# A change to a kernel

A Trainium2 kernel in Tile for eight cores. Each change is traced through the code before it is run; then its result is given, and at the end why.

## The inputs

From the reference program:

~~~python
D_MODEL = 1024
BATCH = 1
SEQ = 2048
DEPTH = 1
N_MEM = 256
GLA_HEADS = 4
GLA_DK = D_MODEL // 16
GLA_DV = D_MODEL // 8
GLA_RANK = 16
GLA_GATE_NORM = 16.0
GLA_CHUNK = 64
SB_HEADS = 4
SB_DH = D_MODEL // 16
SB_BLOCK = 128
SB_GROUPS = 8
MEM_HEADS = 4
MEM_DH = D_MODEL // 16
GLA_QK_W = GLA_HEADS * GLA_DK
GLA_V_W = GLA_HEADS * GLA_DV
SB_W = SB_HEADS * SB_DH
MEM_W = MEM_HEADS * MEM_DH
D_MIX = GLA_V_W + SB_W + MEM_W
SPLIT_NAMES = ("gla_q", "gla_k", "gla_v", "gla_gate", "gla_alpha",
               "sb_q", "sb_k", "sb_v", "sb_gate", "mem_q", "mem_gate")
SPLIT_SIZES = (GLA_QK_W, GLA_QK_W, GLA_V_W, GLA_V_W, GLA_RANK,
               SB_W, SB_W, SB_W, SB_W, MEM_W, MEM_W)
D_IN = 3088
ALPHA = (2.0 * DEPTH) ** 0.25
BETA = (8.0 * DEPTH) ** -0.25
LN_EPS = 1e-5
RMS_EPS = 1e-6
kernel_name = "gla_stickbreaking_memxattn_deepnorm_hybrid"
_drawn_inputs = setup_float32
def setup_float32(seed: int = 0) -> dict:
    key = jax.random.key(0)
    ks = jax.random.split(key, 10)
    x = jax.random.normal(ks[0], (BATCH, SEQ, D_MODEL), jnp.float32)
    mem = jax.random.normal(ks[1], (BATCH, N_MEM, D_MODEL), jnp.float32)
    col_scale = np.full((D_IN,), D_MODEL ** -0.5, np.float32)
    off = 0
    for name, n in zip(SPLIT_NAMES, SPLIT_SIZES):
        if name in ("gla_v", "sb_v"):
            col_scale[off:off + n] *= BETA
        off += n
    w_in = jax.random.normal(ks[2], (DEPTH, D_MODEL, D_IN), jnp.float32) * jnp.asarray(col_scale)
    w_alpha2 = jax.random.normal(ks[3], (DEPTH, GLA_RANK, GLA_QK_W), jnp.float32) * GLA_RANK ** -0.5
    b_alpha = 0.1 * jax.random.normal(ks[4], (DEPTH, GLA_QK_W), jnp.float32)
    gla_norm_w = 1.0 + 0.02 * jax.random.normal(ks[5], (DEPTH, GLA_DV), jnp.float32)
    mkv_scale = np.concatenate([np.full((MEM_W,), D_MODEL ** -0.5, np.float32),
                                np.full((MEM_W,), D_MODEL ** -0.5 * BETA, np.float32)])
    w_mem_kv = jax.random.normal(ks[6], (DEPTH, D_MODEL, 2 * MEM_W), jnp.float32) * jnp.asarray(mkv_scale)
    w_out = jax.random.normal(ks[7], (DEPTH, D_MIX, D_MODEL), jnp.float32) * (D_MIX ** -0.5 * BETA)
    ln_g = 1.0 + 0.02 * jax.random.normal(ks[8], (DEPTH, D_MODEL), jnp.float32)
    ln_b = 0.02 * jax.random.normal(ks[9], (DEPTH, D_MODEL), jnp.float32)
    return {"x": x, "mem": mem, "w_in": w_in, "w_alpha2": w_alpha2, "b_alpha": b_alpha,
            "gla_norm_w": gla_norm_w, "w_mem_kv": w_mem_kv, "w_out": w_out,
            "ln_g": ln_g, "ln_b": ln_b}
def setup_float32(seed=0):
    import zlib
    import numpy as np
    out = dict(_drawn_inputs(seed))
    spreads = {}
    factors = {'mem': 6.657,
     'b_alpha': 6.255,
     'gla_norm_w': 43.02,
     'w_mem_kv': 5.744,
     'ln_g': 8.984,
     'ln_b': 8.555}
    for name, (base, spread) in spreads.items():
        noise = np.random.default_rng([zlib.crc32(name.encode()), seed]).standard_normal(out[name].shape)
        drawn = base * np.exp(spread * noise) if base else spread * noise
        out[name] = __import__('jax').numpy.asarray(drawn.astype(out[name].dtype))
    for name, factor in factors.items():
        out[name] = (out[name] * factor).astype(out[name].dtype)
    return out
def setup_inputs():
    return {k: jnp.asarray(v).astype(jnp.bfloat16) for k, v in setup_float32(0).items()}
~~~

## The kernel

This version passes the check below.

~~~python
import numpy as np
import ml_dtypes
import concourse.bass as bass
import concourse.tile as tile
from concourse import mybir
from concourse.libnrt import PhysicalAddress, get_dma_mask_from_physical, logical_to_physical_core_id
BF = mybir.dt.bfloat16
F32 = mybir.dt.float32
AF = mybir.ActivationFunctionType
OP = mybir.AluOpType
AX = mybir.AxisListType
GROUPS = [list(range(8))]
ALPHA = 2.0 ** 0.25
LN_EPS = 1e-5
RMS_EPS = 1e-6
NARM = 512
ECLAMP = 2.35e17
def input_shard_spec():
    return {}
def _tables():
    bf = ml_dtypes.bfloat16
    k = np.arange(128)[:, None]
    j = np.arange(128)[None, :]
    ident = (k == j).astype(np.float32)
    incl = (k >= j).astype(np.float32)
    comp = (k < j).astype(np.float32)
    rms = np.full((128, 128), 1.0 / 128.0, np.float32)
    tri64 = ((k % 64) <= np.arange(64)[None, :]).astype(np.float32)
    cb = np.concatenate([ident, incl, comp, rms, tri64], axis=1).astype(bf)
    tri = (k < j).astype(np.float32)
    one = np.ones((128, 128), np.float32)
    zero = np.zeros((128, 128), np.float32)
    pm = np.stack([np.concatenate([zero, tri], 1), np.concatenate([tri, one], 1)]).astype(bf)
    cf = np.zeros((2, 128, 8), np.float32)
    cf[:, :64, 0] = 1.0 / 16.0
    cf[:, 64:, 0] = -1.0 / 16.0
    cf[:, :64, 1] = np.log(0.125)
    cf[:, 64:, 2] = 1.0
    cf[1, :, 3] = 1.0
    cf[:, :, 4] = RMS_EPS
    cf[:, :, 5] = LN_EPS
    return cb, pm, cf
def kernel(tc, ins, outs):
    nc = tc.nc
    POOL = mybir.EngineType.Pool
    out = outs[0]
    cb_np, pm_np, cf_np = _tables()
    cb_d = nc.inline_tensor(cb_np, name="cb_tab")
    pm_d = nc.inline_tensor(pm_np, name="pm_tab")
    cf_d = nc.inline_tensor(cf_np, name="cf_tab")
    pid = nc.partition_id()
    par = pid % 2
    hd = pid // 2
    x3 = ins["x"].rearrange("o (b s r) c -> (o s) r b c", s=2, r=128)
    w_in = ins["w_in"][0].rearrange("(kt p) c -> p kt c", p=128)
    with (
        tc.sbuf_pool(name="c", bufs=1) as cp,
        tc.sbuf_pool(name="wk", bufs=1) as wp,
        tc.psum_pool(name="ps", bufs=4) as pp,
        tc.psum_pool(name="psz", bufs=1) as pz,
        tc.psum_pool(name="psr", bufs=1) as pr,
    ):
        nc.scalar.preload_act_table_set("natural_log_exp_and_others")
        cb = cp.tile([128, 576], BF, name="cb")
        cf = cp.tile([128, 8], F32, name="cf")
        pm = cp.tile([128, 2, 128], BF, name="pm")
        xr = cp.tile([128, 8, 1024], BF, name="xr", tag="big")
        wT1 = cp.tile([128, 8, 128], BF, name="wT1")
        wT2 = cp.tile([128, 8, 128], BF, name="wT2")
        wT3 = cp.tile([128, 8, 128], BF, name="wT3")
        wT4 = cp.tile([128, 8, 128], BF, name="wT4")
        wT5 = cp.tile([128, 8, 128], BF, name="wT5")
        wR = cp.tile([128, 8, 192], BF, name="wR")
        wkv = cp.tile([128, 8, 128], BF, name="wkv", tag="w0")
        memr = cp.tile([128, 2, 1024], BF, name="memr", tag="m0")
        wout = cp.tile([128, 8, 1024], BF, name="wout")
        wa2 = cp.tile([128, 128], BF, name="wa2")
        nwb = cp.tile([128, 1], BF, name="nwb")
        lngb = cp.tile([128, 2, 1024], BF, name="lngb")
        xres = [cp.tile([128, 1024], BF, name=f"xres{g}") for g in range(2)]
        zt = cp.tile([128, 512], BF, name="zt")
        nc.vector.memset(zt[:], 0.0)
        zero128 = zt[:, 0:128]
        warm = pp.tile([128, 512], F32, name="warm", tag="ps")
        for i in range(14):
            nc.tensor.matmul(warm[:], zero128, zt[:], start=True, stop=True)
        nc.vector.memset(wT5[:, :, 64:128], 0.0)
        nc.vector.memset(wa2[:], 0.0)
        rmask_t = cp.tile([128, 8, 64], F32, name="rmask")
        nc.vector.memset(rmask_t[:], 1.0)
        nc.vector.memset(rmask_t[:, :, 0:1], 0.0)
        def wl(eng, dst, base, n):
            eng.dma_start(out=dst, in_=w_in[:, :, bass.ds(base + hd * n, n)])
        def xl(i):
            nc.sync.dma_start(
                out=xr[:, 2 * i:2 * i + 2, :],
                in_=x3[bass.ds(par, 1), :, 2 * i:2 * i + 2, :].rearrange("s r b c -> (s r) b c"),
            )
        nc.scalar.dma_start(out=cb[:], in_=cb_d[:])
        xl(0)
        wl(nc.scalar, wT1[:, :, 0:64], 1552, 64)
        wl(nc.scalar, wT1[:, :, 64:128], 1808, 64)
        xl(1)
        wl(nc.scalar, wR[:, :, 0:64], 2064, 64)
        wl(nc.sync, wR[:, :, 64:192], 512, 128)
        xl(2)
        xl(3)
        wl(nc.sync, wT5[:, :, 0:64], 2576, 64)
        nc.sync.dma_start(out=wT5[:, :, 64:80], in_=w_in[:, :, 1536:1552])
        nc.gpsimd.dma_start(out=pm[:], in_=pm_d[bass.ds(par, 1), :, :].rearrange("s p (a c) -> (s p) a c", a=2))
        nc.gpsimd.dma_start(out=cf[:], in_=cf_d[bass.ds(par, 1), :, :].rearrange("s p c -> (s p) c"))
        for e in range(2):
            nc.gpsimd.dma_start(
                out=wa2[64:80, e * 64:e * 64 + 64], in_=ins["w_alpha2"][0][:, bass.ds(hd * 64, 64)]
            )
            nc.gpsimd.dma_start(
                out=wa2[96:97, e * 64:e * 64 + 64], in_=ins["b_alpha"][0:1, bass.ds(hd * 64, 64)]
            )
        nc.gpsimd.dma_start(out=nwb[:], in_=ins["gla_norm_w"][0].rearrange("(p o) -> p o", o=1))
        def loads_b():
            wl(nc.sync, wT4[:, :, 0:64], 2320, 64)
            wl(nc.sync, wT4[:, :, 64:128], 2832, 64)
            nc.sync.dma_start(out=memr[:], in_=ins["mem"][0].rearrange("(t p) c -> p t c", p=128))
            wkv_v = ins["w_mem_kv"][0].rearrange("(kt p) c -> p kt c", p=128)
            for e in range(2):
                nc.sync.dma_start(
                    out=wkv[:, :, e * 64:e * 64 + 64], in_=wkv_v[:, :, bass.ds(e * 256 + hd * 64, 64)]
                )
            wl(nc.sync, wT3[:], 1024, 128)
            wl(nc.sync, wT2[:, :, 0:64], 0, 64)
            wl(nc.sync, wT2[:, :, 64:128], 256, 64)
        def loads_c():
            wo = ins["w_out"][0]
            wouv = wout[:].rearrange("p (h t) c -> p h t c", t=2)
            nc.sync.dma_start(out=wouv[0:64, :, 1, :], in_=wo[512:768, :].rearrange("(h p) c -> p h c", p=64))
            nc.sync.dma_start(out=wouv[64:128, :, 1, :], in_=wo[768:1024, :].rearrange("(h p) c -> p h c", p=64))
            nc.sync.dma_start(out=wouv[:, :, 0, :], in_=wo[0:512, :].rearrange("(h p) c -> p h c", p=128))
            for g in range(2):
                xg = ins["x"][0][g * 1024:g * 1024 + 1024, :].rearrange("(a s j e) c -> s e a j c", a=4, s=2, j=16,
                                                                        e=8)
                for e in range(2):
                    nc.sync.dma_start(out=xres[g][e * 64:e * 64 + 64, :],
                                      in_=xg[e, bass.ds(pid, 1), :, :, :].rearrange("e a j c -> (e a) j c"))
            nc.sync.dma_start(out=lngb[:, 0, :], in_=ins["ln_g"][0:1, :].broadcast_to([128, 1024]))
            nc.sync.dma_start(out=lngb[:, 1, :], in_=ins["ln_b"][0:1, :].broadcast_to([128, 1024]))
        ident = cb[:, 0:128]
        incl = cb[:, 128:256]
        comp = cb[:, 256:384]
        rmsm = cb[:, 384:512]
        tri64 = cb[:, 512:576]
        sgn = cf[:, 0:1]
        lnq = cf[:, 1:2]
        indk = cf[:, 2:3]
        sv = cf[:, 3:4]
        reps = cf[:, 4:5]
        leps = cf[:, 5:6]
        rmask = rmask_t[:].rearrange("p a b -> p (a b)")
        xTt = cp.tile([128, 2, 8, 512], BF, name="xT", tag="bigT")
        xT = [xTt[:, i] for i in range(2)]
        qk = [cp.tile([128, 512], BF, name=f"qk{i}") for i in range(2)]
        vown = [cp.tile([128, 4, 128], BF, name=f"vown{i}") for i in range(2)]
        gv = [cp.tile([128, 4, 128], BF, name=f"gv{i}") for i in range(2)]
        kall = [cp.tile([128, 2, 512], BF, name=f"kall{i}") for i in range(2)]
        vall = [cp.tile([128, 2, 4, 128], BF, name=f"vall{i}") for i in range(2)]
        mqa = [cp.tile([128, 512], BF, name=f"mqa{i}") for i in range(2)]
        gg = [cp.tile([128, 512], BF, name=f"gg{i}") for i in range(2)]
        sg = [cp.tile([128, 512], BF, name=f"sg{i}") for i in range(2)]
        AT = [cp.tile([128, 4, 128], BF, name=f"AT{i}") for i in range(2)]
        kda = [cp.tile([128, 4, 128], BF, name=f"kda{i}") for i in range(2)]
        kdb = [cp.tile([128, 4, 128], BF, name=f"kdb{i}") for i in range(2)]
        ks = [cp.tile([128, 512], BF, name=f"ks{i}") for i in range(2)]
        qk1 = [cp.tile([128, 512], BF, name=f"qk1{i}") for i in range(2)]
        UDown = [cp.tile([64, 516], F32, name=f"UDown{i}") for i in range(2)]
        UDall = [cp.tile([64, 2, 516], F32, name=f"UDall{i}") for i in range(2)]
        Ua = [cp.tile([64, 4, 128], F32, name=f"Ua{i}") for i in range(2)]
        dch = [cp.tile([64, 4, 2], F32, name=f"dch{i}") for i in range(2)]
        Sp = [cp.tile([64, 5, 128], F32, name=f"Sp{i}") for i in range(2)]
        Sa = [cp.tile([128, 4, 128], BF, name=f"Sa{i}") for i in range(2)]
        Sb = [cp.tile([128, 4, 128], BF, name=f"Sb{i}") for i in range(2)]
        kmT = cp.tile([128, 256], BF, name="kmT")
        vm = cp.tile([128, 2, 128], BF, name="vm")
        memT = cp.tile([128, 8, 256], BF, name="memT", tag="m1")
        mix = [[cp.tile([128, 8, 64], BF, name=f"mix{i}_{t}") for t in range(2)] for i in range(2)]
        mrx = [[cp.tile([128, 512], BF, name=f"mrx{i}_{t}") for t in range(2)] for i in range(2)]
        fout = [cp.tile([128, 1024], BF, name=f"fout{i}") for i in range(2)]
        for i in range(2):
            eng = nc.vector if i == 0 else nc.gpsimd
            for t in (vown[i][:, :, 64:128], kall[i][64:128, :, :], AT[i][:], kda[i][:], kdb[i][:],
                      ks[i][64:128, :], Sa[i][64:128], Sb[i][64:128]):
                eng.memset(t, 0.0)
            nc.gpsimd.memset(mqa[i][96:128, :], 0.0)
            nc.gpsimd.memset(mqa[i][96:97, :], 1.0)
        nc.gpsimd.memset(kmT[64:128, :], 0.0)
        nc.gpsimd.memset(vm[:, :, 0:64], 0.0)
        nc.gpsimd.memset(Sp[0][:, 0, :], 0.0)
        def psb():
            return pp.tile([128, 512], F32, name="ps", tag="ps")
        def psb16(shape):
            return pp.tile(shape, BF, name="ps16", tag="ps")
        def target(arm, r):
            ph = logical_to_physical_core_id(arm.logical - arm.logical % 8 + r, arm.node_id_4)
            pa = PhysicalAddress.from_phys(ph, node_id=arm.node_id_4)
            return dict(pid=pa.pnc, routing_id=pa.rid, dma_engine_mask=get_dma_mask_from_physical(int(arm) % 128, ph))
        ecount = [0]
        def evac(out_ap, in_ap):
            ecount[0] += 1
            if ecount[0] % 2:
                nc.vector.tensor_copy(out_ap, in_ap)
            else:
                nc.scalar.copy(out_ap, in_ap)
        def x_transposes(hf):
            for b in range(4):
                ps = psb16([128, 8, 128])
                for kt in range(8):
                    nc.tensor.transpose(ps[:, kt, :], xr[:, hf * 4 + b, kt * 128:kt * 128 + 128], ident)
                evac(xT[hf][:, :, b * 128:b * 128 + 128], ps[:])
        def projT(w, hf):
            ps = psb()
            for kt in range(8):
                nc.tensor.matmul(ps[:], w[:, kt, :], xT[hf][:, kt, :], start=kt == 0, stop=kt == 7)
                if kt % 2 and kt < 7:
                    yield
            return ps
        def proj_qk(hf):
            ps = yield from projT(wT1, hf)
            nc.vector.tensor_copy(qk[hf][:], ps[:])
        def proj_v(hf):
            for b2 in range(2):
                ps = pp.tile([128, 2, 192], F32, name="psv", tag="ps")
                for b in range(2):
                    blk = b2 * 2 + b
                    for kt in range(8):
                        nc.tensor.matmul(ps[:, b, :], xT[hf][:, kt, blk * 128:blk * 128 + 128], wR[:, kt, :],
                                         start=kt == 0, stop=kt == 7)
                nc.vector.tensor_copy(vown[hf][:, b2 * 2:b2 * 2 + 2, 0:64], ps[:, :, 0:64])
                nc.scalar.copy(gv[hf][:, b2 * 2:b2 * 2 + 2, :], ps[:, :, 64:192])
        def pair_exchange(pairs, n):
            with tc.collective(replica_groups=GROUPS, shared_outs=[d[:] for d, _ in pairs], sems=1,
                               alternate_barrier_sems=True) as cc:
                (rv,) = cc.sems
                for arm in tc.SwitchCoreId([POOL], n=NARM):
                    r = arm.logical % 8
                    for dst in (r, r ^ 1):
                        t = target(arm, dst)
                        for dt, src in pairs:
                            np_ = src.shape[0]
                            d = dt[0:np_, r % 2]
                            cc.remote_dma(d, src, remote_sem=rv, **t)
                cc.wait_inc(rv, 16 * 2 * len(pairs), acquire=[d[:] for d, _ in pairs])
        def kv_exchange(hf):
            pair_exchange([(kall[hf], qk[hf][64:128, :]), (vall[hf], vown[hf][:])], 2)
        def proj_mqa(hf):
            ps = yield from projT(wT5, hf)
            nc.scalar.copy(mqa[hf][0:96, :], ps[0:96, :])
            yield
        def gate(w, hf, dst):
            ps = yield from projT(w, hf)
            t = wp.tile([128, 512], F32, name="gt")
            nc.scalar.activation(t[:], ps[:], AF.Exp, scale=-1.0)
            nc.vector.tensor_scalar_min(t[:], t[:], ECLAMP)
            nc.scalar.activation(t[:], t[:], AF.Ln, bias=1.0)
            nc.scalar.activation(t[:], t[:], AF.Exp, scale=-1.0)
            nc.vector.tensor_tensor(dst[hf][:], ps[:], t[:], op=OP.mult)
            yield
        def mixmul(hf, t, psl, src, gt):
            nc.vector.tensor_tensor(mix[hf][t][psl].rearrange("p S i -> p i S"),
                                    src[psl].rearrange("p (i S) -> p i S", S=8),
                                    gt[hf][psl].rearrange("p (i S) -> p i S", S=8), op=OP.mult)
        def mem_kv():
            for t in range(2):
                ps = psb16([128, 8, 128])
                for kt in range(8):
                    nc.tensor.transpose(ps[:, kt, :], memr[:, t, kt * 128:kt * 128 + 128], ident)
                evac(memT[:, :, t * 128:t * 128 + 128], ps[:])
                yield
            ps = pp.tile([128, 256], F32, name="pskm", tag="ps")
            for kt in range(8):
                nc.tensor.matmul(ps[:], wkv[:, kt, :], memT[:, kt, :], start=kt == 0, stop=kt == 7)
            nc.vector.tensor_copy(kmT[0:64, :], ps[0:64, :])
            yield
            ps = pp.tile([128, 2, 128], F32, name="psvm", tag="ps")
            for t in range(2):
                for kt in range(8):
                    nc.tensor.matmul(ps[:, t, :], memT[:, kt, t * 128:t * 128 + 128], wkv[:, kt, :],
                                     start=kt == 0, stop=kt == 7)
            nc.vector.tensor_copy(vm[:, :, 64:128], ps[:, :, 64:128])
            yield
        def mem_s(hf):
            pn = wp.tile([128, 4, 256], BF, name="pn")
            for b2 in range(2):
                ps = pp.tile([128, 2, 256], F32, name="pss", tag="ps")
                for b in range(2):
                    blk = b2 * 2 + b
                    nc.tensor.matmul(ps[:, b, :], mqa[hf][:, blk * 128:blk * 128 + 128], kmT[:], start=True, stop=True)
                mx = wp.tile([128, 2], F32, name="mx", bufs=2)
                nc.vector.tensor_reduce(mx[:], ps[:], axis=AX.X, op=OP.max)
                nmx = wp.tile([128, 2], F32, name="nmx", bufs=2)
                nc.vector.tensor_scalar_mul(nmx[:], mx[:], -0.125)
                sm = wp.tile([128, 2], F32, name="sm", bufs=2)
                pe = wp.tile([128, 2, 256], BF, name="pe")
                for b in range(2):
                    nc.scalar.activation(pe[:, b, :], ps[:, b, :], AF.Exp, bias=nmx[:, b:b + 1], scale=0.125,
                                         accum_out=sm[:, b:b + 1])
                rs = wp.tile([128, 2], F32, name="rs", bufs=2)
                nc.vector.reciprocal(rs[:], sm[:])
                for b in range(2):
                    nc.vector.tensor_scalar_mul(pn[:, b2 * 2 + b, :], pe[:, b, :], rs[:, b:b + 1])
            return pn
        def mem_t(hf, pn):
            pT = pp.tile([128, 2, 512], BF, name="pT", tag="ps")
            for b in range(4):
                for t in range(2):
                    nc.tensor.transpose(pT[:, t, b * 128:b * 128 + 128], pn[:, b, t * 128:t * 128 + 128], ident)
            pTs = wp.tile([128, 2, 512], BF, name="pTs")
            nc.vector.tensor_copy(pTs[:], pT[:])
            return pTs
        def mem_o(hf, pTs):
            for t in range(2):
                nc.tensor.matmul(oaccs[hf][:], vm[:, t, :], pTs[:, t, :], start=False, stop=False,
                                 skip_group_check=True)
        def gla_a(hf):
            pl = psb()
            nc.tensor.matmul(pl[:], wa2[:], mqa[hf][:], start=True, stop=True)
            ax = wp.tile([128, 512], F32, name="ax")
            nc.scalar.activation(ax[:], pl[:], AF.Abs)
            m0 = wp.tile([128, 512], F32, name="m0")
            nc.scalar.activation(ax[:], ax[:], AF.Exp, scale=-1.0)
            nc.scalar.activation(ax[:], ax[:], AF.Ln, bias=1.0)
            nc.vector.scalar_tensor_tensor(m0[:], pl[:], 0.0, ax[:], op0=OP.min, op1=OP.subtract)
            G = wp.tile([128, 8, 64], F32, name="G")
            Gf = G[:].rearrange("p a b -> p (a b)")
            nc.vector.tensor_tensor_scan(Gf, rmask, m0[:], 0.0, op0=OP.mult, op1=OP.add)
            Tk = wp.tile([128, 8, 1], F32, name="Tk", bufs=2)
            nc.vector.tensor_scalar_mul(Tk[:], G[:, :, 63:64], indk)
            D1 = wp.tile([128, 8, 64], F32, name="D1", bufs=2)
            nc.gpsimd.tensor_tensor(D1[:], G[:], Tk[:].broadcast_to([128, 8, 64]), op=OP.subtract)
            D2 = wp.tile([128, 8, 64], F32, name="D2", bufs=2)
            nc.gpsimd.tensor_tensor(D2[:], G[:], G[:, :, 31:32].broadcast_to([128, 8, 64]), op=OP.subtract)
            nc.vector.tensor_scalar(D2[:], D2[:], -640.0, 640.0, op0=OP.max, op1=OP.min)
            nc.scalar.activation(D1[:], D1[:], AF.Exp, scale=sgn, bias=lnq)
            nc.scalar.activation(D2[:], D2[:], AF.Exp, scale=sgn, bias=lnq)
            nc.scalar.activation(dch[hf][:].rearrange("p b t -> p (b t)"), G[0:64, :, 63], AF.Exp, scale=1.0 / 16.0)
            return D1, D2
        def gla_b(hf, D1, D2):
            ps = yield from projT(wT2, hf)
            E1 = D1[:].rearrange("p a b -> p (a b)")
            E2 = D2[:].rearrange("p a b -> p (a b)")
            nc.vector.tensor_tensor(qk1[hf][:], ps[:], E1, op=OP.mult)
            q2 = wp.tile([128, 512], BF, name="q2")
            nc.vector.tensor_tensor(q2[:], ps[:], E2, op=OP.mult)
            nc.scalar.copy(ks[hf][0:64, :], q2[64:128, :])
            return q2
        def gla_c(hf, q2):
            pA = pp.tile([128, 4, 128], F32, name="pA", tag="ps")
            for b in range(4):
                sl = slice(b * 128, b * 128 + 128)
                nc.tensor.matmul(pA[:, b, :], ks[hf][:, sl], q2[:, sl], start=True, stop=True)
            for e in range(2):
                pr_ = slice(e * 64, e * 64 + 64)
                nc.vector.tensor_tensor(
                    AT[hf][pr_, :, e * 64:e * 64 + 64], pA[pr_, :, e * 64:e * 64 + 64],
                    tri64[pr_, :].unsqueeze(1).broadcast_to([64, 4, 64]), op=OP.mult)
            pk = psb16([128, 4, 128])
            for b in range(4):
                nc.tensor.transpose(pk[:, b, :], qk1[hf][:, b * 128:b * 128 + 128], ident)
            nc.vector.tensor_copy(kda[hf][0:64, :, 0:64], pk[0:64, :, 64:128])
            nc.vector.tensor_copy(kdb[hf][64:128, :, 0:64], pk[64:128, :, 64:128])
        def gla_d(hf):
            pU = pp.tile([128, 4, 128], F32, name="pU", tag="ps")
            for b in range(4):
                nc.tensor.matmul(pU[:, b, :], kda[hf][:, b, :], gv[hf][:, b, :], start=True, stop=True)
            nc.scalar.copy(Ua[hf][:], pU[0:64])
            pV = pp.tile([128, 4, 128], F32, name="pV", tag="ps")
            for b in range(4):
                nc.tensor.matmul(pV[:, b, :], kdb[hf][:, b, :], gv[hf][:, b, :], start=True, stop=True)
            U = UDown[hf][:, 0:512].rearrange("p (b v) -> p b v", b=4)
            t = wp.tile([64, 4, 128], F32, name="ut")
            nc.gpsimd.tensor_tensor(t[:], Ua[hf][:], dch[hf][:, :, 1:2].broadcast_to([64, 4, 128]), op=OP.mult)
            nc.vector.tensor_tensor(U, t[:], pV[0:64], op=OP.add)
            nc.vector.tensor_tensor(UDown[hf][:, 512:516], dch[hf][:, :, 0], dch[hf][:, :, 1], op=OP.mult)
        def gla_state(hf):
            Ue = UDall[hf][:, 0, 0:512].rearrange("p (b v) -> p b v", b=4)
            Uo = UDall[hf][:, 1, 0:512].rearrange("p (b v) -> p b v", b=4)
            De = UDall[hf][:, 0, 512:516]
            Do = UDall[hf][:, 1, 512:516]
            Up = wp.tile([64, 4, 128], F32, name="Up")
            nc.gpsimd.tensor_tensor(Up[:], Ue, Do.unsqueeze(2).broadcast_to([64, 4, 128]), op=OP.mult)
            nc.gpsimd.tensor_tensor(Up[:], Up[:], Uo, op=OP.add)
            Dp = wp.tile([64, 4], F32, name="Dp", bufs=2)
            nc.gpsimd.tensor_tensor(Dp[:], De, Do, op=OP.mult)
            c1 = wp.tile([64, 4], F32, name="c1", bufs=2)
            nc.gpsimd.tensor_scalar(c1[:], De, 1.0, sv[0:64, :], op0=OP.subtract, op1=OP.mult)
            nc.gpsimd.tensor_scalar_add(c1[:], c1[:], 1.0)
            for p in range(4):
                last = Sp[1][:, 0, :] if (hf == 0 and p == 3) else Sp[hf][:, p + 1, :]
                nc.vector.scalar_tensor_tensor(last, Sp[hf][:, p, :], Dp[:, p:p + 1], Up[:, p, :],
                                               op0=OP.mult, op1=OP.add)
            t = wp.tile([64, 4, 128], F32, name="st")
            nc.gpsimd.tensor_tensor(t[:], Sp[hf][:, 0:4, :], c1[:].unsqueeze(2).broadcast_to([64, 4, 128]), op=OP.mult)
            so = wp.tile([64, 4, 128], F32, name="so")
            nc.vector.scalar_tensor_tensor(so[:], Ue, sv[0:64, :], t[:], op0=OP.mult, op1=OP.add)
            nc.gpsimd.tensor_copy(Sa[hf][0:64], so[:])
            t2 = wp.tile([64, 4, 128], F32, name="st2")
            nc.gpsimd.tensor_tensor(t2[:], so[:], dch[hf][:, :, 0:1].broadcast_to([64, 4, 128]), op=OP.mult)
            nc.gpsimd.tensor_tensor(Sb[hf][0:64], t2[:], Ua[hf][:], op=OP.add)
        def gla_out(hf):
            po = pp.tile([128, 512], F32, name="po", tag="ps")
            for b in range(4):
                sl = slice(b * 128, b * 128 + 128)
                m = nc.tensor.matmul(po[:, sl], gv[hf][:, b, :], AT[hf][:, b, :], start=True, stop=False,
                                     skip_group_check=True)
                if b == 0:
                    after_sb(m)
                for e, S in ((0, Sa), (1, Sb)):
                    s2 = slice(b * 128 + e * 64, b * 128 + e * 64 + 64)
                    nc.tensor.matmul(po[:, s2], S[hf][:, b, :], qk1[hf][:, s2], start=False, stop=e == 1,
                                     skip_group_check=True)
            sq = wp.tile([128, 512], BF, name="sq")
            nc.scalar.activation(sq[:], po[:], AF.Square)
            pq = psb()
            nc.tensor.matmul(pq[:], rmsm, sq[:], start=True, stop=True)
            rn = wp.tile([128, 512], F32, name="rn")
            nc.scalar.activation(rn[:], pq[:], AF.Ln, bias=reps)
            nc.scalar.activation(rn[:], rn[:], AF.Exp, scale=-0.5)
            on = wp.tile([128, 512], BF, name="on")
            nc.vector.scalar_tensor_tensor(on[:], po[:], nw32[:], rn[:], op0=OP.mult, op1=OP.mult)
            mixmul(hf, 0, slice(0, 128), on, gg)
        oaccs = []
        last = [None]
        def after_sb(inst):
            if last[0] is not None:
                tc.add_manual_dep(inst.ins, last[0].ins.name, mybir.DependencyInfo(
                    mybir.DependencyClass.Sync, mybir.DependencyReason.DATA), reason="order")
        def sb_all():
            seq = [(g, p) for g in range(2) for p in range(4 * g + 3, -1, -1)]
            def zstep(g, p):
                kh, kb = p // 4, p % 4
                c0 = max(0, p - 4 * g) * 128
                ksl = slice(kb * 128, kb * 128 + 128)
                z = pz.tile([128, 2, 512], F32, name="z", tag="z")
                for e in range(2):
                    nc.tensor.matmul(z[:, e, c0:512], kall[kh][:, 1 - e, ksl], qk[g][:, c0:512], start=True, stop=True)
                ee = wp.tile([128, 2, 512], BF, name="ee", bufs=3)
                nc.scalar.activation(ee[:, :, c0:512], z[:, :, c0:512], AF.Exp, scale=0.125)
                c1 = c0
                if p >= 4 * g:
                    c1 = c0 + 128
                    nc.vector.scalar_tensor_tensor(ee[:, :, c0:c1], ee[:, :, c0:c1], ECLAMP, pm[:],
                                                   op0=OP.min, op1=OP.mult)
                if c1 < 512:
                    nc.vector.tensor_scalar_min(ee[:, :, c1:512], ee[:, :, c1:512], ECLAMP)
                return ee
            def lnstep(g, p, ee):
                c0 = max(0, p - 4 * g) * 128
                sp = wp.tile([128, 2, 512], BF, name="sp", bufs=2)
                nc.scalar.activation(sp[:, :, c0:512], ee[:, :, c0:512], AF.Ln, bias=1.0)
                return sp
            ee = zstep(*seq[0])
            sp = lnstep(*seq[0], ee)
            yield
            for i, (g, p) in enumerate(seq):
                kh, kb = p // 4, p % 4
                c0 = max(0, p - 4 * g) * 128
                if p == 4 * g + 3:
                    run = pr.tile([128, 512], F32, name="run", tag="run")
                    nc.tensor.matmul(run[:], zero128, zt[:], start=True, stop=False, skip_group_check=True)
                    oacc = pr.tile([128, 512], F32, name="oacc", tag="oacc")
                    oaccs.append(oacc)
                    nc.tensor.matmul(oacc[:], zero128, zt[:], start=True, stop=False, skip_group_check=True)
                ww = wp.tile([128, 2, 512], BF, name="ww", bufs=2)
                def inc(e):
                    nc.tensor.matmul(run[:, c0:512], incl, sp[:, e, c0:512], start=False, stop=False,
                                     skip_group_check=True)
                    nc.scalar.activation(ww[:, e, c0:512], run[:, c0:512], AF.Exp, scale=-1.0)
                def cmp(e):
                    nc.tensor.matmul(run[:, c0:512], comp, sp[:, e, c0:512], start=False, stop=False,
                                     skip_group_check=True)
                def wmul(e):
                    nc.vector.tensor_tensor(ww[:, e, c0:512], ww[:, e, c0:512], ee[:, e, c0:512], op=OP.mult)
                def pv(e):
                    last[0] = nc.tensor.matmul(oacc[:, c0:512], vall[kh][:, 1 - e, kb, :], ww[:, e, c0:512], start=False,
                                     stop=(p == 0 and e == 1), skip_group_check=True)
                inc(0)
                if i + 1 < len(seq):
                    ee2 = zstep(*seq[i + 1])
                wmul(0)
                yield
                cmp(0)
                inc(1)
                if i + 1 < len(seq):
                    sp2 = lnstep(*seq[i + 1], ee2)
                wmul(1)
                yield
                if p > 0:
                    cmp(1)
                pv(0)
                pv(1)
                if p == 0:
                    mixmul(g, 1, slice(0, 128), oacc, sg)
                    yield "done"
                else:
                    yield
                if i + 1 < len(seq):
                    ee, sp = ee2, sp2
        def mix_a2a(g, t):
            with tc.collective(replica_groups=GROUPS, shared_outs=[mrx[g][t][:]], sems=1) as cc:
                (rv,) = cc.sems
                n = cc.remote_dma_broadcast_einops(mrx[g][t][:], mix[g][t][:], remote_sem=rv,
                                                   rearrange="R p S i -> S p (R i)")
                cc.wait_inc(rv, n, acquire=[mrx[g][t][:]])
        def out_proj_t(g, t, pss, last):
            if pss is None:
                pss = [psb(), psb()]
            for n in range(2):
                for h in range(4):
                    nc.tensor.matmul(pss[n][:], mrx[g][t][:, h * 128:h * 128 + 128], wout[:, h * 2 + t, n * 512:n * 512 + 512],
                                     start=(last == 0 and h == 0), stop=(last == 1 and h == 3), skip_group_check=True)
                    if h % 2:
                        yield
            return pss
        def out_ln(g, pss):
            y = cp.tile([128, 1024], F32, name=f"y{g}", tag=f"m{g}")
            st = wp.tile([128, 2, 6], F32, name="st6", bufs=2)
            for n in range(2):
                nsl = slice(n * 512, n * 512 + 512)
                nc.vector.scalar_tensor_tensor(y[:, nsl], xres[g][:, nsl], ALPHA, pss[n][:], op0=OP.mult, op1=OP.add)
                nc.vector.bn_stats(st[:, n, :], y[:, nsl])
            ag = wp.tile([128, 2], F32, name="ag", bufs=2)
            nc.vector.bn_aggr(ag[:], st[:].rearrange("p a b -> p (a b)"))
            rst = wp.tile([128, 1], F32, name="rst", bufs=2)
            nc.scalar.activation(rst[:], ag[:, 1:2], AF.Ln, bias=leps)
            nc.scalar.activation(rst[:], rst[:], AF.Exp, scale=-0.5)
            yn = cp.tile([128, 1024], BF, name=f"yn{g}", tag="w0")
            for n in range(2):
                nsl = slice(n * 512, n * 512 + 512)
                nc.vector.tensor_scalar(yn[:, nsl], y[:, nsl], ag[:, 0:1], rst[:], op0=OP.subtract, op1=OP.mult)
                nc.vector.tensor_tensor(yn[:, nsl], yn[:, nsl], lngb[:, 0, nsl], op=OP.mult)
                nc.vector.tensor_tensor(fout[g][:, nsl], yn[:, nsl], lngb[:, 1, nsl], op=OP.add)
        def gather_sends(cc, sems, fin, g):
            for arm in tc.SwitchCoreId([POOL], n=NARM):
                r = arm.logical % 8
                t = target(arm, 0)
                for q in range(4):
                    cc.remote_dma(fin[q * 32:q * 32 + 32, r, :], fout[g][q * 32:q * 32 + 32, :],
                                  remote_sem=sems[q], **t)
        def gather_waits(cc, sems, fin):
            for arm in tc.SwitchCoreId([POOL], n=NARM):
                if arm.logical % 8 == 0:
                    base = arm.logical - arm.logical % 8
                    for q in range(4):
                        n = 0
                        for r in range(8):
                            me = logical_to_physical_core_id(base + r, arm.node_id_4)
                            n += bin(get_dma_mask_from_physical(me, int(arm) % 128)).count("1")
                        cc.wait_inc(sems[q], n, acquire=[fin[q * 32:q * 32 + 32]])
        def out_write(g, fin):
            ov = out[0][g * 1024:g * 1024 + 1024, :].rearrange("(a s j e) c -> s a j (e c)", a=4, s=2, j=16)
            for q in range(4):
                eng = nc.sync if q % 2 == 0 else nc.scalar
                eng.dma_start(out=ov[q // 2, 2 * (q % 2):2 * (q % 2) + 2],
                              in_=fin[q * 32:q * 32 + 32].rearrange("p r c -> p (r c)"))
        def run_all(gen):
            for _ in gen:
                pass
        nw32 = cp.tile([128, 1], F32, name="nw32")
        def fill():
            DA = gla_a(0)
            yield from gate(wT4, 0, sg)
            yield from mem_kv()
            DB = gla_a(1)
            q2 = yield from gla_b(0, *DA)
            pn0 = mem_s(0)
            yield
            yield from gate(wT3, 0, gg)
            gla_c(0, q2)
            gla_d(0)
            pair_exchange([(UDall[0], UDown[0][:])], 1)
            yield
            pTs = mem_t(0, pn0)
            yield
            q2 = yield from gla_b(1, *DB)
            mem_o(0, pTs)
            yield
            pn1 = mem_s(1)
            yield
            yield from gate(wT4, 1, sg)
            gla_c(1, q2)
            gla_d(1)
            pair_exchange([(UDall[1], UDown[1][:])], 1)
            yield
            nc.vector.tensor_copy(nw32[:], nwb[:])
            gla_state(0)
            mix_a2a(0, 1)
            gla_out(0)
            mix_a2a(0, 0)
            yield
            pTs = mem_t(1, pn1)
            yield
            mem_o(1, pTs)
            yield
            yield from gate(wT3, 1, gg)
            gla_state(1)
            gla_out(1)
            pss0 = [psb(), psb()]
            yield from out_proj_t(0, 1, pss0, 0)
            yield from out_proj_t(0, 0, pss0, 1)
            out_ln(0, pss0)
            yield
        with tc.manual_schedule(engines={mybir.EngineType.PE, mybir.EngineType.Pool, mybir.EngineType.SP}):
            x_transposes(0)
            run_all(proj_qk(0))
            proj_v(0)
            kv_exchange(0)
            nc.vector.tensor_copy(wT4[0:1, 0, 0:1], vown[0][0:1, 3, 0:1])
            loads_b()
            x_transposes(1)
            run_all(proj_mqa(0))
            run_all(proj_qk(1))
            proj_v(1)
            run_all(proj_mqa(1))
            kv_exchange(1)
            nc.vector.tensor_copy(wout[0:1, 1, 0:1], kall[1][0:1, 0, 0:1])
            loads_c()
        fin0 = cp.tile([128, 8, 1024], BF, name="fin0", tag="big")
        for q in range(8):
            nc.vector.memset(fin0[:, q, :], 0.0)
        F = fill()
        for _ in sb_all():
            for _ in range(2):
                next(F, None)
        run_all(F)
        fin1 = cp.tile([128, 8, 1024], BF, name="fin1", tag="bigT")
        for q in range(8):
            nc.vector.memset(fin1[:, q, :], 0.0)
        with tc.collective(replica_groups=GROUPS, shared_outs=[mrx[1][0][:], mrx[1][1][:], fin0[:]], sems=6) as cc:
            for t in range(2):
                if t == 1:
                    gather_sends(cc, cc.sems[2:], fin0, 0)
                n = cc.remote_dma_broadcast_einops(mrx[1][t][:], mix[1][t][:], remote_sem=cc.sems[t],
                                                   rearrange="R p S i -> S p (R i)")
                cc.wait_inc(cc.sems[t], n, acquire=[mrx[1][t][:]])
            gather_waits(cc, cc.sems[2:], fin0)
        out_write(0, fin0)
        pss1 = [psb(), psb()]
        run_all(out_proj_t(1, 0, pss1, 0))
        run_all(out_proj_t(1, 1, pss1, 1))
        out_ln(1, pss1)
        with tc.collective(replica_groups=GROUPS, shared_outs=[fin1[:]], sems=4, alternate_barrier_sems=True) as cc:
            gather_sends(cc, cc.sems, fin1, 1)
            gather_waits(cc, cc.sems, fin1)
        out_write(1, fin1)
~~~

## The check

Each version is built for the chip and then run in the instruction-level simulator with its race detector on. The run must end, and the outputs must be finite and agree with the reference within bounds. A version can fail by a data race, a semaphore race, a deadlock, NaN or inf, wrong values, a read of memory that it has not written, or a refusal by the build. The simulator fills memory that was never written with NaN and refuses most reads of bytes that still belong to an earlier tile. Tile gives a tile its slot at its first write; tiles of one tag take their slots in the order in which the code first writes them, while other ready work may be reordered; a deadlock over slots is found when the kernel is built.

## Change 1, to the kernel above

~~~diff
--- before.py
+++ after.py
@@ -118,6 +118,8 @@
             )
         nc.gpsimd.dma_start(out=nwb[:], in_=ins["gla_norm_w"][0].rearrange("(p o) -> p o", o=1))
         def loads_b():
+            wl(nc.sync, wT2[:, :, 0:64], 0, 64)
+            wl(nc.sync, wT2[:, :, 64:128], 256, 64)
             wl(nc.sync, wT4[:, :, 0:64], 2320, 64)
             wl(nc.sync, wT4[:, :, 64:128], 2832, 64)
             nc.sync.dma_start(out=memr[:], in_=ins["mem"][0].rearrange("(t p) c -> p t c", p=128))
@@ -127,8 +129,6 @@
                     out=wkv[:, :, e * 64:e * 64 + 64], in_=wkv_v[:, :, bass.ds(e * 256 + hd * 64, 64)]
                 )
             wl(nc.sync, wT3[:], 1024, 128)
-            wl(nc.sync, wT2[:, :, 0:64], 0, 64)
-            wl(nc.sync, wT2[:, :, 64:128], 256, 64)
         def loads_c():
             wo = ins["w_out"][0]
             wouv = wout[:].rearrange("p (h t) c -> p h t c", t=2)
@@ -559,59 +559,53 @@
                 eng = nc.sync if q % 2 == 0 else nc.scalar
                 eng.dma_start(out=ov[q // 2, 2 * (q % 2):2 * (q % 2) + 2],
                               in_=fin[q * 32:q * 32 + 32].rearrange("p r c -> p (r c)"))
+        def drain(gen):
+            while True:
+                try:
+                    next(gen)
+                except StopIteration as e:
+                    return e.value
         def run_all(gen):
             for _ in gen:
                 pass
         nw32 = cp.tile([128, 1], F32, name="nw32")
+        done = []
         def fill():
-            DA = gla_a(0)
             yield from gate(wT4, 0, sg)
             yield from mem_kv()
-            DB = gla_a(1)
-            q2 = yield from gla_b(0, *DA)
             pn0 = mem_s(0)
             yield
             yield from gate(wT3, 0, gg)
-            gla_c(0, q2)
-            gla_d(0)
-            pair_exchange([(UDall[0], UDown[0][:])], 1)
-            yield
             pTs = mem_t(0, pn0)
             yield
-            q2 = yield from gla_b(1, *DB)
             mem_o(0, pTs)
             yield
             pn1 = mem_s(1)
             yield
-            yield from gate(wT4, 1, sg)
-            gla_c(1, q2)
-            gla_d(1)
-            pair_exchange([(UDall[1], UDown[1][:])], 1)
-            yield
-            nc.vector.tensor_copy(nw32[:], nwb[:])
-            gla_state(0)
-            mix_a2a(0, 1)
             gla_out(0)
             mix_a2a(0, 0)
             yield
+            yield from gate(wT4, 1, sg)
             pTs = mem_t(1, pn1)
             yield
+            while not done:
+                yield
+            yield
+            pss0 = [psb(), psb()]
+            yield from out_proj_t(0, 0, pss0, 0)
+            yield from out_proj_t(0, 1, pss0, 1)
+            out_ln(0, pss0)
             mem_o(1, pTs)
             yield
             yield from gate(wT3, 1, gg)
-            gla_state(1)
             gla_out(1)
-            pss0 = [psb(), psb()]
-            yield from out_proj_t(0, 1, pss0, 0)
-            yield from out_proj_t(0, 0, pss0, 1)
-            out_ln(0, pss0)
             yield
         with tc.manual_schedule(engines={mybir.EngineType.PE, mybir.EngineType.Pool, mybir.EngineType.SP}):
             x_transposes(0)
             run_all(proj_qk(0))
             proj_v(0)
             kv_exchange(0)
-            nc.vector.tensor_copy(wT4[0:1, 0, 0:1], vown[0][0:1, 3, 0:1])
+            nc.vector.tensor_copy(wT2[0:1, 0, 0:1], vown[0][0:1, 3, 0:1])
             loads_b()
             x_transposes(1)
             run_all(proj_mqa(0))
@@ -624,14 +618,23 @@
         fin0 = cp.tile([128, 8, 1024], BF, name="fin0", tag="big")
         for q in range(8):
             nc.vector.memset(fin0[:, q, :], 0.0)
+        nc.vector.tensor_copy(nw32[:], nwb[:])
+        for hf in range(2):
+            q2 = drain(gla_b(hf, *gla_a(hf)))
+            gla_c(hf, q2)
+            gla_d(hf)
+            pair_exchange([(UDall[hf], UDown[hf][:])], 1)
+        gla_state(0)
+        gla_state(1)
         F = fill()
-        for _ in sb_all():
+        for ev in sb_all():
+            if ev == "done" and not done:
+                mix_a2a(0, 1)
+                done.append(1)
             for _ in range(2):
                 next(F, None)
         run_all(F)
         fin1 = cp.tile([128, 8, 1024], BF, name="fin1", tag="bigT")
-        for q in range(8):
-            nc.vector.memset(fin1[:, q, :], 0.0)
         with tc.collective(replica_groups=GROUPS, shared_outs=[mrx[1][0][:], mrx[1][1][:], fin0[:]], sems=6) as cc:
             for t in range(2):
                 if t == 1:
@@ -643,9 +646,35 @@
         out_write(0, fin0)
         pss1 = [psb(), psb()]
         run_all(out_proj_t(1, 0, pss1, 0))
+        warm = pz.tile([128, 2, 512], F32, name="warm2", tag="z")
+        for i in range(10):
+            m = nc.tensor.matmul(warm[:, 0, :], zero128, zt[:], start=True, stop=True)
+            if i == 0:
+                after_sb(m)
         run_all(out_proj_t(1, 1, pss1, 1))
         out_ln(1, pss1)
         with tc.collective(replica_groups=GROUPS, shared_outs=[fin1[:]], sems=4, alternate_barrier_sems=True) as cc:
-            gather_sends(cc, cc.sems, fin1, 1)
-            gather_waits(cc, cc.sems, fin1)
+            for arm in tc.SwitchCoreId([POOL], n=NARM):
+                r = arm.logical % 8
+                for q in range(4):
+                    psl = slice(q * 32, q * 32 + 32)
+                    if r == 0:
+                        cc.remote_dma(fin1[psl, 0, :], fout[1][psl, :], remote_sem=cc.sems[q], **target(arm, 0))
+                    else:
+                        cc.remote_dma(fin1[psl, r, :], fout[1][psl, :], remote_sem=cc.sems[q], **target(arm, 0))
+                if r != 0:
+                    base = arm.logical - r
+                    t = target(arm, r)
+                    full = t["dma_engine_mask"]
+                    for q in range(4):
+                        psl = slice(q * 32, q * 32 + 32)
+                        for k in range(8):
+                            half = get_dma_mask_from_physical(
+                                logical_to_physical_core_id(base + k, arm.node_id_4),
+                                logical_to_physical_core_id(base, arm.node_id_4))
+                            m = full if bin(half).count("1") == 16 else 0x00FF
+                            cc.remote_dma(fin1[psl, k, :], fout[1][psl, :], remote_sem=cc.sems[q],
+                                          pid=t["pid"], routing_id=t["routing_id"], dma_engine_mask=m)
+            for q in range(4):
+                cc.wait_inc(cc.sems[q], 96, acquire=[fin1[q * 32:q * 32 + 32]])
         out_write(1, fin1)
~~~

### Trace

1. Hunks, in order.
   - `loads_b`: the two `wT2` loads move from last to first on the sync queue.
   - Helpers: `drain` and the list `done` are added.
   - `fill`: loses `gla_a`, `gla_b`, `gla_c`, `gla_d`, both `UDall` exchanges, `gla_state`, the `nw32` copy and `mix_a2a(0, 1)`; gains a spin on `done`; `pss0`, `out_proj_t` and `out_ln(0)` move before `mem_o(1)`.
   - Token copy: its target changes from `wT4` to `wT2`.
   - Main body: GLA work for both halves now precedes `sb_all`; `mix_a2a(0, 1)` is issued on the event `"done"`.
   - `fin1` (tag `bigT`): its memsets go.
   - `warm2` (pool `psz`, tag `z`): ten matmuls are added.
   - Final collective: self-sends on cores 1 to 7, and a wait of 96 on four semaphores on every core.

2. `loads_b` and the token. The vector copy writes `wT2[0:1, 0, 0:1]`, then the `wT2` DMAs overwrite columns 0:64 and 64:128 of all 8 kt. Tile sees the write-after-write on `wT2`, so the copied element cannot survive. `wT4` loses only that token; its two loads still cover 128 columns. No reader of `wT2` (`gla_b`) is traced before `loads_b`. Closed.

3. `drain(gla_b(hf, *gla_a(hf)))`. `gla_b` ends with `return q2`, and `projT` returns `ps` through `yield from`; `e.value` is therefore the tile. For hf=0: `mqa[0]`, `wa2` and `xT[0]` are written in the manual block. `q2` has one slot; `gla_c(0, q2)` is traced before hf=1 writes the next `q2`. `D1`, `D2` and `Tk` have two slots. `gla_c` needs `ks`, `tri64` and `qk1`; `gla_d` needs `gv`, from `proj_v`, and `dch`, from `gla_a`. All are written earlier.

4. State. `gla_state(0)` reads `UDall[0]`, acquired by its exchange, and `Sp[0][:, 0, :]`, memset to zero. At p=3 it writes `Sp[1][:, 0, :]`, which `gla_state(1)` reads at p=0. `Up`, `st`, `so` and `st2` are single slots, each consumed in its own call. `nw32` is now written before either `gla_out`. Closed.

5. Does `fill` put `mem_o(0)` into `oacc` before `mixmul(0, 1)` reads it? `next` counts: `gate(wT4, 0)` makes 3+1, so 4; `mem_kv` 4, so 8; `mem_s(0)` 9; `gate(wT3, 0)` 13; `mem_t(0)` 14; `mem_o(0)` 15; `mem_s(1)` 16; `gla_out(0)` and `mix_a2a(0, 0)` 17; `gate(wT4, 1)` 21; `mem_t(1)` 22; then the spin. `sb_all` yields once, then three times a block; the g=0 "done" is event 13, after 24 `next` calls. `mem_o(0)` is in call 15, event 8, and `oaccs[0]` is appended between events 1 and 2. `sg[0]` is complete at call 4. `mixmul(0, 1)` is thus traced after all its producers.

6. The spin. Calls 23 and 24 find `done` empty. At event 13 the loop runs `mix_a2a(0, 1)`, with `mix[0][1]` just written, appends 1, and call 25 leaves the spin at the extra `yield`. Call 26 starts `out_proj_t(0, 0, pss0, 0)`. The two projections take 4 yields each, calls 26 to 33; then call 34 does `out_ln(0)` and `mem_o(1)`. Is `oaccs[1]` present? It is appended right after event 13, and call 34 is in event 17. The g=1 read of it by `mixmul` precedes event 37, so `mem_o(1)` and `sg[1]` are in time. `gla_out(1)` falls at call 39, event 20.

7. Slots of `ps` (4 banks). `pss0` takes two slots at calls 26 and 28; until `out_ln(0)` reads them no other `ps` tile is made, since `sb_all` uses `psz` and `psr` only. Accumulation: `start=(last == 0 and h == 0)` clears each bank once, under t=0; t=1 ends with `stop`. The t=0 and t=1 order is swapped against the earlier code, but each matmul picks `wout[:, h * 2 + t]` by t, so the sum is unchanged. Could PE waiting for `mrx[0][1]` close a cycle? That exchange needs only g=0 results and Pool work traced earlier, on every core alike; no g=1 result feeds it.

8. Shared tags of `out_ln(0)`. `y0` takes `m0` after `memr`, whose last reader is `mem_kv` (call 6); `yn0` takes `w0` after `wkv` (call 8). `xres` and `lngb` come from `loads_c`. `pTs` of half 1 is held from call 22 to 34 with no third `pTs`. No stall over slots.

9. `gla_out(0)` at call 17 calls `after_sb(m)`, with `last[0]` being a `pv` already traced; a backward dependency alone, with no wait for a slot in the chain, cannot form a cycle. For `warm2`, the z slot (2 banks) is free once the last `ee` Exp has read it. Ten `start=True, stop=True` matmuls write bank 0 of the pair, 512 fp32, one bank each, operands in SBUF. Nothing reads it, and `pss1` is in other banks.

10. `fin1` without memset: who fills it? Core 0: core r sends `fin1[psl, r, :]` for q=0..3, so r=0..7 cover all 8 columns and 128 partitions. Cores 1 to 7: the inner loop over k=0..7 copies their own `fout[1]` into `fin1[psl, k, :]`, again all bytes. So `out_write` reads written data everywhere. Those cores now write their own rows repeated instead of zeros. The gather shows core 0 holding the result; how the check selects cores is not printed. The first write of `fin1` is now under `shared_outs=[fin1[:]]`; `mrx` and `UDall` are also first written that way. Here the slot came from `xT`, whose last reader is `gate(wT3, 1, gg)`, far upstream of `fout[1]`; but a sender on another core must still await core 0's readiness, which the collective with `shared_outs` exists to signal.

11. Count 96. On core 0 it must equal the sum over k of mask bits, formerly computed. `bin(half).count("1") == 16 else 0x00FF` treats masks as 16 or 8 bits; four of each gives 64+32=96. The mask function is not printed. `pair_exchange` waits 16 for each of two sends, so self and neighbour masks have 16, and `full` has 16. On core r≠0 the same k pattern gives 16 or 8 per send, the same sum as on core 0. The Trainium skill's page on DMA says that only the full increment means all data has landed; the wait asks for the full sum from all eight sends of a q, so no partial meeting is possible. The sends of core r to column r carry core 0's semaphore, not its own. Closed provided the four-and-four split holds.

12. Semaphore reuse between collectives: the order stays kv, kv, UD, UD with `alternate_barrier_sems`, then two mix exchanges, the combined one and the final one. Only the two mix exchanges swap t. All cores trace the same sequence. In the last one, arms differ in sends (4 against 36), but the wait is common.

13. Weighing: no step ended in a fault. The riskiest new access is the read of `fin1` by `out_write(1, fin1)` after a constant wait; the line closing it is `cc.wait_inc(cc.sems[q], 96, acquire=...)` with the eight-column self-fill. If the split differed, a hang or a race would follow; next would come a rule on a first write of a reused slot by a remote send. The forecast is a pass.

Verdict before the run: it passes the check (chance of passing: 77 in 100).

### Result

The version passed the check.

## Why change 1 passed

A near version read memory that it had not written, or went out of bounds:

~~~text
concourse.bass_interp.WorkerFailure: Worker process crashed during simulation: 1 (exit code 1), 4 (exit code 1), 5 (exit code 1), 8 (exit code 1)
Worker 1 raised RuntimeError: Attempt to read data for sbuf tensor mix0_1_220 (id: 71) accessed memory that's uninitialized
(The other workers' errors are in this exception's `raised`, and on stderr.)
~~~

From that version to this one:

~~~diff
--- before.py
+++ after.py
@@ -570,4 +570,5 @@
                 pass
         nw32 = cp.tile([128, 1], F32, name="nw32")
+        done = []
         def fill():
             yield from gate(wT4, 0, sg)
@@ -586,6 +587,8 @@
             yield
             yield from gate(wT4, 1, sg)
-            mix_a2a(0, 1)
             pTs = mem_t(1, pn1)
+            yield
+            while not done:
+                yield
             yield
             pss0 = [psb(), psb()]
@@ -625,5 +628,8 @@
         gla_state(1)
         F = fill()
-        for _ in sb_all():
+        for ev in sb_all():
+            if ev == "done" and not done:
+                mix_a2a(0, 1)
+                done.append(1)
             for _ in range(2):
                 next(F, None)
~~~

Core rule, from the code: trace order fixes which write a read follows, so `mix_a2a(0, 1)` must be traced after `mixmul(g, 1, slice(0, 128), oacc, sg)` for g=0, the only writer of `mix[0][1]`. That call runs just before `yield "done"`, event 13 of `sb_all`. Two `next(F, None)` follow each event, so 24 calls of `fill` precede it.

In the near version the exchange stood after `gate(wT4, 1, sg)`, which takes calls 18 to 21. It was therefore traced in call 22, after event 11, two events before the writer. The message names `mix0_1` as uninitialized on worker 1, which matches; the other three workers' errors are not printed.

Here `if ev == "done" and not done:` traces the exchange right after the writer, and `while not done:` holds `fill` (calls 23 and 24) until then. Call 25 passes the spin; call 26 starts `out_proj_t`, and t=1, the reader of `mrx[0][1]`, starts in call 30. In the kernel before the change the exchange came in call 29, after event 15, so the longer `fill` protected it.

On a chip. No chip run of this version is shown, and a pass in the simulator leaves that open.

The trace in hindsight. The forecast was right. Step 6 decided it: at event 13 "`mix[0][1]` just written", with step 5's 24 calls; the recount agrees. Step 13 ranked the `fin1` read above this access, though the near run shows that the exchange could break. One remark in step 3 is false, without effect on the verdict: `wa2` is written by its memset and its gpsimd DMAs before the manual block, not in it. The other steps hold.

Step 11 rested on the mask function, which is not printed; the pass fits its four-and-four split, giving 64+32=96 on each core. Step 10 left open how the check treats cores 1 to 7, and the pass leaves nothing failing there. The dropped `fin1` memsets are likewise settled for the simulator by the eight-column sends.

To carry over. When a generator interleaved with another is shortened or reordered, recount its calls against the other's events: each exchange must be traced after the write of its source.
